# A change to a kernel

A Trainium2 kernel in raw Bass. Each change is traced through the code before it is run; then its result is given, and at the end why.

## The inputs

From the reference program:

~~~python
D_MODEL = 1024
BATCH = 1
SEQ = 256
DEPTH = 2
CHUNK = 64
N_MEM = 256
EPS = 1e-6
MEM_HEADS = 4
MEM_HEAD_DIM = 64
MEM_WIDTH = MEM_HEADS * MEM_HEAD_DIM
MAIN_WIDTH = D_MODEL - MEM_WIDTH
GLA_HEADS = 4
GLA_KEY_WIDTH = MAIN_WIDTH // 2
GLA_DK = GLA_KEY_WIDTH // GLA_HEADS
GLA_DV = MAIN_WIDTH // GLA_HEADS
GLA_GATE_RANK = 16
GLA_GATE_TAU = 16.0
FOX_HEADS = 12
FOX_HEAD_DIM = MAIN_WIDTH // FOX_HEADS
FOX_QBLOCK = 128
D_FF = 2816
N_EXPERTS = 8
TOP_K = 2
N_A_LAYERS = DEPTH // 2
N_B_LAYERS = DEPTH - N_A_LAYERS
N_DENSE = (DEPTH + 1) // 2
N_MOE = DEPTH // 2
A_IN_WIDTH = 2 * GLA_KEY_WIDTH + 2 * MAIN_WIDTH + GLA_GATE_RANK + MEM_WIDTH
B_IN_WIDTH = MAIN_WIDTH + MEM_WIDTH
KV_WIDTH = 2 * MAIN_WIDTH + FOX_HEADS
kernel_name = 'hybrid_gla_fox_yoco_moe_encoder'
_drawn_inputs = setup_inputs
def setup_inputs(seed: int = 0) -> dict:
    key = jax.random.key(seed)
    ks = jax.random.split(key, 24)
    f32 = jnp.float32
    def nrm(k, shape, fan_in):
        return jax.random.normal(k, shape, f32) * (fan_in ** -0.5)
    def gain(k, shape):
        return 1.0 + 0.02 * jax.random.normal(k, shape, f32)
    return {
        'x': jax.random.normal(ks[0], (BATCH, SEQ, D_MODEL), f32),
        'mem': jax.random.normal(ks[1], (BATCH, N_MEM, D_MODEL), f32),
        'norm_mix': gain(ks[2], (DEPTH, D_MODEL)),
        'norm_mem': gain(ks[3], (DEPTH, D_MODEL)),
        'norm_ffn': gain(ks[4], (DEPTH, D_MODEL)),
        'norm_kv': gain(ks[5], (D_MODEL,)),
        'norm_final': gain(ks[6], (D_MODEL,)),
        'w_in_a': nrm(ks[7], (N_A_LAYERS, D_MODEL, A_IN_WIDTH), D_MODEL),
        'w_gla_gate2': nrm(ks[8], (N_A_LAYERS, GLA_GATE_RANK, GLA_KEY_WIDTH), GLA_GATE_RANK),
        'b_gla_gate2': 0.01 * jax.random.normal(ks[9], (N_A_LAYERS, GLA_KEY_WIDTH), f32),
        'gla_onorm': gain(ks[10], (N_A_LAYERS, GLA_DV)),
        'w_in_b': nrm(ks[11], (N_B_LAYERS, D_MODEL, B_IN_WIDTH), D_MODEL),
        'w_kv': nrm(ks[12], (D_MODEL, KV_WIDTH), D_MODEL),
        'b_forget': 3.0 + 0.5 * jax.random.normal(ks[13], (FOX_HEADS,), f32),
        'w_mem_kv': nrm(ks[14], (DEPTH, D_MODEL, 2 * MEM_WIDTH), D_MODEL),
        'w_out': nrm(ks[15], (DEPTH, MAIN_WIDTH + MEM_WIDTH, D_MODEL), MAIN_WIDTH + MEM_WIDTH),
        'w_ff_gate': nrm(ks[16], (N_DENSE, D_MODEL, D_FF), D_MODEL),
        'w_ff_up': nrm(ks[17], (N_DENSE, D_MODEL, D_FF), D_MODEL),
        'w_ff_down': nrm(ks[18], (N_DENSE, D_FF, D_MODEL), D_FF),
        'w_router': nrm(ks[19], (N_MOE, D_MODEL, N_EXPERTS), D_MODEL),
        'w_moe_gate': nrm(ks[20], (N_MOE, N_EXPERTS, D_MODEL, D_FF), D_MODEL),
        'w_moe_up': nrm(ks[21], (N_MOE, N_EXPERTS, D_MODEL, D_FF), D_MODEL),
        'w_moe_down': nrm(ks[22], (N_MOE, N_EXPERTS, D_FF, D_MODEL), D_FF),
    }
def setup_inputs(seed=0):
    import zlib
    import numpy as np
    out = dict(_drawn_inputs(seed))
    spreads = {}
    factors = {'norm_mem': 3.531,
     'norm_kv': 3.634,
     'norm_final': 20.676,
     'b_gla_gate2': 13.149,
     'gla_onorm': 3.046,
     'norm_ffn': 2.976}
    for name, (base, spread) in spreads.items():
        noise = np.random.default_rng([zlib.crc32(name.encode()), seed]).standard_normal(out[name].shape)
        drawn = base * np.exp(spread * noise) if base else spread * noise
        out[name] = __import__('jax').numpy.asarray(drawn.astype(out[name].dtype))
    for name, factor in factors.items():
        out[name] = (out[name] * factor).astype(out[name].dtype)
    return out
~~~

## The kernel

This version passes the check below. Parts that the changes do not touch are left out, as marked.

~~~python
import concourse.bass as bass
from concourse import mybir
from contextlib import ExitStack
import numpy as np
F32 = mybir.dt.float32
F32R = mybir.dt.float32r
I32 = mybir.dt.int32
U32 = mybir.dt.uint32
ALU = mybir.AluOpType
ACT = mybir.ActivationFunctionType
AX = mybir.AxisListType.X
P = 128
D = 1024
KC = D // P
S = 256
TB = S // P
EPS = 1e-6
MAIN = 768
MEMW = 256
MH, MD = 4, 64
GH, DK, DV = 4, 96, 192
RANK = 16
CHUNK = 64
LEVELS = 6
FH, FD = 12, 64
DFF = 2816
FC = 256
NF = DFF // FC
NE = 8
CAP = 128
UNIT = 4096
DOWN = 2048
NBODY = 2 * NF
TURNS = NE // 2
GU_SLOTS = (0, 1, 2) * 6 + (0, 1, 0, 2)
GU_PARTS, D_PARTS = 4, 2
NEG = -1e30
def constant_columns():
    at, cols = {}, 0
    for name, n in (("ident", P), ("tri16", P), ("tri", P), ("ones", P), ("levels", LEVELS * P),
                    ("causal", 3 * P), ("slots", 2 * P), ("earlier", NE * NE), ("mhalf", 8)):
        at[name] = (cols, n)
        cols += n
    return at, cols
def constant_table():
    at, cols = constant_columns()
    c = np.zeros((P, cols), np.float32)
    i = np.arange(P)
    s, t = i[:, None], i[None, :]
    def put(name, value):
        c[:, at[name][0]:at[name][0] + at[name][1]] = value
    put("ident", s == t)
    put("tri16", ((s <= t) & (s // CHUNK == t // CHUNK)) / 16.0)
    put("tri", s <= t)
    put("ones", 1.0)
    put("levels", np.concatenate(
        [(s // (2 * h) == t // (2 * h)) & (s % (2 * h) < h) & (t % (2 * h) >= h)
# ... lines 58 to 64 stand in the diff
    return c
def early_jobs():
    names = [f"TX{i}" for i in range(4)] + ["GLR", "Z0", "Z1", "Q0", "Q1", "K0", "K1"]
    names += [f"TM{i}" for i in range(4)] + ["B0", "B1", "MQ", "KM0", "VM0"]
    names += ["L0_0", "L0_1", "V00", "V10", "L1_0", "L1_1", "V01", "V11", "L2_0", "L2_1"]
    names += ["KM1", "L3_0", "L3_1", "VM1", "L4_0", "L4_1", "SM0", "SM1", "L5_0", "L5_1"]
    names += ["SM2", "SM3", "L6_0", "L6_1", "KH0", "KH1", "R00", "R10", "R01", "R11"]
    names += [f"U{c}_{hp}" for c in range(3) for hp in range(2)]
    names += [f"PM{i}" for i in range(4)] + ["MV"]
    names += ["O00", "O01", "O10", "O11"]
    names += [f"TO{i}" for i in range(4)] + ["WA0", "WA1", "WB0", "WB1"]
    names += [f"TF{i}" for i in range(4)]
    jobs = [(n, i % 8) for i, n in enumerate(names)]
    jobs += [(f"Y{i}", i) for i in range(4)]
    for f in range(NF):
        jobs += [(f"G{f}_{b}", 4 + b) for b in range(TB)] + [(f"T{f}", 6 + f % 2)]
    names = [f"TK{i}" for i in range(4)] + ["FG", "FK0", "FK1", "FK2", "CC"]
    names += ["FV00", "FV10", "FV01", "FV11", "FQ0", "FQ1", "FQ2", "MQ1"]
    names += [f"N{i}" for i in range(4)]
    names += [f"S{h}" for h in range(FH)] + [f"PN{i}" for i in range(4)] + ["MW"]
    for h in range(FH):
        names += [f"PF{h}"] + ([f"FO{(h - 2) // 4}"] if h >= 2 and (h - 2) % 4 == 0 else [])
    names += [f"TP{i}" for i in range(4)] + ["XA0", "XA1", "XB0", "XB1"]
    names += [f"TR{i}" for i in range(4)] + ["RL", "POS", "CNT"]
    jobs += [(n, i % 8) for i, n in enumerate(names)]
    return jobs
def expert_jobs():
    jobs = []
    for u in range(2):
        jobs += [((u, f"D{half}"), half) for half in range(2)]
        for fc in range(NF):
            jobs += [((u, f"T{fc}"), 4)]
            jobs += [((u + 1, "G0") if fc == NF - 1 else (u, f"G{fc + 1}"), g_bank(NF * u + fc + 1))]
        jobs += [((u, "SC0"), 5), ((u, "SC1"), 6), ((u, "SC2"), 7), ((u, "SC3"), 5), ((u, "ST"), 6)]
        jobs += [((u + 1, "GH0"), 7), ((u + 1, "GH1"), 5), ((u + 1, "GL0"), 6), ((u + 1, "GL1"), 7)]
    return jobs
def g_bank(j):
    return 2 + j % 2
def program(nc, a, table, out):
    at, ncols = constant_columns()
    ctx = ExitStack()
    with ctx:
        base = (nc.sbuf_base + 63) // 64 * 64
        def place(name, at_, n, dt=F32):
            return nc.alloc_sbuf_tensor_at(name, [P, n], dt, offset=base + 4 * at_)[:, :]
        sems = {}
        def sem(name):
            if name not in sems:
                sems[name] = ctx.enter_context(nc.semaphore(name))
            return sems[name]
        X, CONST, SMALLS, ROW = 0, 2048, 4096, 4736
        XS, MIXED, HT, EXTRA = 5760, 7808, 9856, 11904
        RAW, SPLIT = 16104, 16104 + 4 * UNIT
        assert ncols <= 2048 and base + 4 * (SPLIT + 4 * UNIT + 2 * DOWN) <= nc.sbuf_usable_end
        consts = place("consts", CONST, ncols)
        x = place("x", X, TB * D).rearrange("p (b d) -> p b d", b=TB)
        xs = place("xs", XS, TB * D).rearrange("p (b d) -> p b d", b=TB)
        hT = place("hT", HT, KC * S).rearrange("p (c s) -> p c s", c=KC)
        mixed = place("mixed", MIXED, TB * D).rearrange("p (b d) -> p b d", b=TB)
        extra = place("extra", EXTRA, 4200)
        small = place("small", SMALLS, 640)
        gain_row = place("gain_row", ROW, D)
        raw = place("raw", RAW, 4 * UNIT).rearrange("p (s n) -> p s n", s=4)
        raw_down = raw[:, 3, :].rearrange("p (s n) -> p s n", s=2)
        arena = place("arena", SPLIT, 4 * UNIT + 2 * DOWN)
        gu_hi, gu_lo = ([place(f"gu_{n_}{i}", SPLIT + (2 * i + j) * UNIT, UNIT, F32R) for i in range(2)]
                        for j, n_ in enumerate(("hi", "lo")))
        down_hi, down_lo = (place(f"down_{n_}", SPLIT + 4 * UNIT + j * DOWN, DOWN, F32R)
                            for j, n_ in enumerate(("hi", "lo")))
        psum = [ctx.enter_context(nc.psum_tensor(f"bank{i}", [P, 512], F32)) for i in range(8)]
        counts = place("counts", SMALLS + 600, 16)
        over = place("over", SMALLS + 616, 2, I32)
        class Carve:
            def __init__(self, base):
                self.base, self.n = base, 0
            def __call__(self, n, at=None):
                lo = self.n if at is None else at
                self.n = lo + n
                assert self.n <= self.base.shape[1], (self.n, self.base.shape)
                return self.base[:, lo:lo + n]
        def const(name):
            lo, n = at[name]
            return consts[:, lo:lo + n]
        ident = const("ident")
# ... lines 149 to 194 left out
        e_xT = [[t_.rearrange("p (c s) -> p c s", c=KC) for t_ in split_tile(f"expert_xT{i}", hi_at, lo_at, KC * CAP)]
                for i, (hi_at, lo_at) in enumerate(((HT, HT + KC * CAP), (ROW, CONST + at["levels"][0])))]
        assert KC * CAP <= at["levels"][1] + at["causal"][1] and KC * CAP <= D
# ... lines 198 to 200 left out
        e_sg, e_h = place("expert_silu", at_, FC), place("expert_h", at_ + FC, FC)
        e_hT = [t_.rearrange("p (j t) -> p j t", j=2) for t_ in split_tile("expert_hT", at_ + 512, at_ + 768, 2 * CAP)]
        perm = place("perm", at_ + 1024, TB * CAP).rearrange("p (b s) -> p b s", b=TB)
        perm_r = place("perm_r", at_ + 1280, TB * CAP, F32R).rearrange("p (b s) -> p b s", b=TB)
        scat = place("scat", at_ + 1536, S, F32R).rearrange("p (b t) -> p b t", b=TB)
        slot_gate = place("slot_gate", SMALLS + 624, 2)[:, 0:1]
# ... lines 207 to 250 left out
        def filled(eng, name):
            b, n = fill[name]
            eng.wait_ge(sem(f"bank{b}_full"), n)
        def read(eng, name):
            b, n = fill[name]
            eng.wait_ge(sem(f"bank{b}_read"), n)
        def free(eng, name):
            b, n = fill[name]
            if n > 1:
                eng.wait_ge(sem(f"bank{b}_read"), n - 1)
# ... lines 261 to 272 left out
        def count_filled(eng, count):
            eng.wait_ge(sem(f"bank{count[0]}_full"), count[1])
        def count_read(eng, count):
            eng.wait_ge(sem(f"bank{count[0]}_read"), count[1])
        def e_filled(eng, T, u, name):
            count_filled(eng, e_count(T, u, name))
        def e_read(eng, T, u, name):
            count_read(eng, e_count(T, u, name))
        def e_free(eng, T, u, name):
            count_read(eng, e_count(T, u, name, less=1))
        def e_place(u, name):
            return next(b for (v_, n_), (b, _) in e_fill.items() if n_ == name and (v_ - u) % 2 == 0)
# ... lines 285 to 287 left out
            return sem(f"bank{e_place(u, name)}_full")
        def e_read_sem(name, u=0):
            return sem(f"bank{e_place(u, name)}_read")
        def chunk_done(eng, T, j):
            u, fc = divmod(j, NF)
            if fc == NF - 1:
                e_filled(eng, T, u, "D1")
            else:
                n = T[1] + TURNS * T[0]
                eng.wait_ge(sem("expert_chunks"), n * (2 * (NF - 1)) + ((NF - 1) * u + fc + 1))
        def chunk_no(n, j):
            return n * NBODY + (NF + j)
        def cols(wt, lo, hi):
            return wt.rearrange("(p c) n -> p c n", c=KC)[:, :, lo:hi]
        w_in_a, w_in_b = a["w_in_a"][0], a["w_in_b"][0]
        GLA_UNITS = [
            ("gates", 0, cols(w_in_a, 2304, 2576), "MQ"),
            ("q", 1, cols(w_in_a, 0, 384), "Q1"),
            ("k", 2, cols(w_in_a, 384, 768), "K1"),
            ("mem0", 3, cols(a["w_mem_kv"][0], 0, 512), "VM0"),
            ("v0", 1, cols(w_in_a, 768, 1152), "V10"),
            ("v1", 2, cols(w_in_a, 1152, 1536), "V11"),
            ("mem1", 0, cols(a["w_mem_kv"][1], 0, 512), "VM1"),
            ("r0", 3, cols(w_in_a, 1536, 1920), "R10"),
            ("r1", 1, cols(w_in_a, 1920, 2304), "R11"),
            ("out0a", 2, cols(a["w_out"][0], 0, 512), "WA1"),
            ("out0b", 0, cols(a["w_out"][0], 512, 1024), "WB1"),
        ]
        FOX_UNITS = [
            ("fk0", 0, cols(a["w_kv"], 0, 384), "FK1"),
            ("fk1", 1, cols(a["w_kv"], 384, 768), "FK2"),
            ("fv0", 2, cols(a["w_kv"], 768, 1152), "FV10"),
            ("fv1", 3, cols(a["w_kv"], 1152, 1536), "FV11"),
            ("fq0", 0, cols(w_in_b, 0, 384), "FQ1"),
            ("fq1", 1, cols(w_in_b, 384, 768), "FQ2"),
            ("fmq", 2, cols(w_in_b, 768, 1024), "MQ1"),
            ("out1a", 3, cols(a["w_out"][1], 0, 512), "XA1"),
            ("out1b", 2, cols(a["w_out"][1], 512, 1024), "XB1"),
        ]
        DENSE_GU = [(1 + f_) % 3 for f_ in range(NF)]
        arrived, unit_slot, loaded = {}, {}, [0] * 4
        for name, s_, _, _ in GLA_UNITS:
            loaded[s_] += 16
            arrived[name], unit_slot[name] = loaded[s_], s_
        for f_ in range(NF):
            loaded[DENSE_GU[f_]] += 32
            arrived[f"gu{f_}"] = loaded[DENSE_GU[f_]]
        for name, s_, _, _ in FOX_UNITS:
            loaded[s_] += 16
            arrived[name], unit_slot[name] = loaded[s_], s_
        DENSE_DOWN = [16 * (f_ // 2 + 1) for f_ in range(NF)]
        down_loaded = [16 * len(range(s_, NF, 2)) for s_ in range(2)]
        def weights(eng, name):
            s_ = unit_slot[name]
            eng.wait_ge(sem(f"raw{s_}_loaded"), arrived[name])
            src = next(u[2] for u in GLA_UNITS + FOX_UNITS if u[0] == name)
            return piece(raw[:, s_, :], 0, KC, src.shape[2])
        def piece(slot, lo, nc_, n):
            return slot[:, lo:lo + nc_ * n].rearrange("p (c n) -> p c n", c=nc_)
        def gu_arrived(eng, n, j):
            s_ = GU_SLOTS[j]
            eng.wait_ge(sem(f"raw{s_}_loaded"), n * (32 * GU_SLOTS.count(s_)) + (loaded[s_] + 32 * GU_SLOTS[:j + 1].count(s_)))
            return raw[:, s_, :]
        def dense_gu_arrived(eng, fc):
            eng.wait_ge(sem(f"raw{DENSE_GU[fc]}_loaded"), arrived[f"gu{fc}"])
        def down_arrived(eng, n, j):
            s_ = j % 2
            eng.wait_ge(sem(f"down{s_}_loaded"), n * (16 * NF) + (down_loaded[s_] + 16 * (j // 2 + 1)))
            return raw_down[:, s_, :]
        def fox_head_done(eng, h):
            if h % 4 == 3:
                filled(eng, f"FO{h // 4}")
            else:
                eng.wait_ge(sem("fox_heads"), 3 * (h // 4) + h % 4 + 1)
        SMALL = 16 * 16
# ... lines 363 to 369 stand in the diff
        def _(sp):
            def unit(name, s_, src):
                n = src.shape[2]
                sp.dma_start(piece(raw[:, s_, :], 0, KC, n), src).then_inc(sem(f"raw{s_}_loaded"), 16)
            def gate_up(s_, wg, wu):
                for i, src in enumerate((wg, wu)):
                    sp.dma_start(piece(raw[:, s_, :], 2048 * i, KC, FC), src).then_inc(sem(f"raw{s_}_loaded"), 16)
            def down(s_, wd):
                sp.dma_start(raw_down[:, s_, :].rearrange("p (j n) -> p j n", j=2), wd).then_inc(sem(f"down{s_}_loaded"), 16)
            LAG = 2
            def dense_downs(f_):
                return {0: [0], 1: [], 2: [], NF - 1: [NF - 3, NF - 2, NF - 1]}.get(f_, [f_ - LAG])
            last = {}
            for name, s_, src, job in GLA_UNITS:
                if s_ in last:
                    filled(sp, last[s_])
                unit(name, s_, src)
                last[s_] = job
            wg, wu, wd = a["w_ff_gate"][0], a["w_ff_up"][0], a["w_ff_down"][0]
            for f_ in range(NF):
                s_ = DENSE_GU[f_]
                if f_ < 3:
                    filled(sp, last[s_])
                else:
                    sp.wait_ge(sem("gu_split"), GU_PARTS * (f_ - 2))
                gate_up(s_, cols(wg, f_ * FC, (f_ + 1) * FC), cols(wu, f_ * FC, (f_ + 1) * FC))
                for i in dense_downs(f_):
                    if i == 0:
                        filled(sp, last[3])
                    elif i >= 2:
                        sp.wait_ge(sem("down_split"), D_PARTS * (i - 1))
                    down(i % 2, wd[i * FC:(i + 1) * FC, :].rearrange("(p j) n -> p j n", j=2))
            last = {}
            for name, s_, src, job in FOX_UNITS:
                if s_ in last:
                    filled(sp, last[s_])
                elif s_ == 3:
                    sp.wait_ge(sem("down_split"), D_PARTS * NF)
                else:
                    was = max(f_ for f_ in range(NF) if DENSE_GU[f_] == s_)
                    sp.wait_ge(sem("gu_split"), GU_PARTS * (was + 1))
                unit(name, s_, src)
                last[s_] = job
            def expert_gate_up(e, j):
                lo = (j % NF) * FC
                gate_up(GU_SLOTS[j], *(a[wt][0, bass.ds(e, 1), :, lo:lo + FC].rearrange("a (p c) n -> (a p) c n", c=KC)
                                       for wt in ("w_moe_gate", "w_moe_up")))
            def expert_down(e, j):
                lo = (j % NF) * FC
                down(j % 2, a["w_moe_down"][0, bass.ds(e, 1), lo:lo + FC, :].rearrange("a (p j) n -> (a p) j n", j=2))
            AHEAD = 3
            def load_gate_up(n, t_, j, first):
                s_ = GU_SLOTS[j]
                if not first:
                    was = max(i for i in range(j - NBODY, j) if GU_SLOTS[i] == s_)
                    sp.wait_ge(sem("gu_split"), (chunk_no(n, was) + 1) * GU_PARTS)
                else:
                    filled(sp, last[s_])
                expert_gate_up(t_ * 2 + j // NF, j)
            def load_down(n, t_, j, first=False):
                if not first or j >= 2:
                    sp.wait_ge(sem("down_split"), (chunk_no(n, j - 2) + 1) * D_PARTS)
                elif j == 0:
                    filled(sp, last[3])
                expert_down(t_ * 2 + j // NF, j)
            def experts(k):
                n = TURNS * k
                if k > 0:
                    sp.wait_ge(sem("final_gain_loaded"), 16)
                load_gate_up(n, 0, 0, k == 0)
                load_down(n, 0, 0, k == 0)
                load_gate_up(n, 0, 1, k == 0)
                load_gate_up(n, 0, 2, k == 0)
                def turn(t_, final):
                    n = t_ + TURNS * k
# ... lines 445 to 472 left out
        def _(act):
# ... lines 474 to 480 left out
            def split_high(src, dst, parts, done, which=None):
                n = src.shape[1] // parts
# ... lines 483 to 675 left out
            def tokens(dst, *counts_):
                for i, count in enumerate(counts_):
                    count_filled(act, count)
                    nc.scalar.activation(dst[:, 4 * i:4 * i + 4, :].rearrange("p c s -> p (c s)"), psum[count[0]][:, 0:4 * CAP],
                                         ACT.Copy).then_inc(sem(f"bank{count[0]}_read"), 1)
            def silu(count):
                count_filled(act, count)
                nc.scalar.activation(e_sg[0:CAP, :], psum[count[0]][0:CAP, 0:FC], ACT.Silu).then_inc(sem("expert_silu"), 1)
            def outputs(*counts_):
                for half, count in enumerate(counts_):
                    count_filled(act, count)
                    nc.scalar.activation(e_y[0][0:CAP, 512 * half:512 * half + 512], psum[half][0:CAP, :], ACT.Copy,
                                         scale=slot_gate[0:CAP, :]).then_inc(sem("y_high"), 1)
            def experts(k):
                def turn(t_, final):
                    T, n = (k, t_), t_ + TURNS * k
                    for j in range(NBODY):
# ... lines 693 to 700 left out
                        nc.scalar.activation(e_hT[0][:, :, :].rearrange("p j t -> p (j t)"), e_bank(f"T{fc}")[:, 0:2 * CAP],
                                             ACT.Copy).then_inc(sem("hT_high"), 1)
                        if fc == 4:
                            e_filled(act, T, u, "ST")
                            nc.scalar.activation(scat[0:CAP, :, :].rearrange("p b t -> p (b t)"), e_bank("ST")[0:CAP, 0:S], ACT.Copy)
                            nc.scalar.activation(slot_gate[0:CAP, :], e_bank("ST")[0:CAP, S:S + 1], ACT.Copy).then_inc(e_read_sem("ST"), 1)
# ... lines 707 to 731 left out
        def _(pool):
            pool.dma_start(consts[:, :], table).then_inc(sem("table_loaded"), 16)
# ... lines 734 to 749 left out
            half = const("mhalf")
            for name in ("x", "mem", "gla", "ffn0", "kv", "ffn1", "final"):
                pool.wait_ge(sem(f"mean_{name}"), 1)
                dst, src = (o_rstd, o_mean) if name == "gla" else (rstd[name], mean[name])
                nc.gpsimd.tensor_tensor(dst, src, half[:, 0:dst.shape[1]], ALU.pow).then_inc(sem(f"rstd_{name}"), 1)
        @block.vector
        def _(dve):
# ... lines 757 to 761 left out
            def evacuate(name, outs_ins):
                filled(dve, name)
                for o, i, sc in outs_ins:
                    last = nc.vector.tensor_copy(o, i) if sc is None else nc.vector.tensor_scalar(o, i, sc, None, ALU.mult)
                last.then_inc(read_sem(name), 1)
            def normed(name, src, dst, key):
                dve.wait_ge(sem(f"squares_{name}"), 2)
                nc.vector.tensor_scalar(mean[name], square[name], 1.0 / D, EPS, ALU.mult, ALU.add).then_inc(sem(f"mean_{name}"), 1)
                dve.wait_ge(sem(f"rstd_{name}"), 1)
                for b in range(TB):
                    nc.vector.tensor_scalar(dst[:, b, :], src[:, b, :], rstd[name][:, b:b + 1], None,
                                            ALU.mult).then_inc(sem(key), 1)
# ... lines 774 to 791 left out
            nc.vector.scalar_tensor_tensor(ez, zz, -1.0, zz, ALU.mult, ALU.min).then_inc(sem("gate_abs"), 1)
# ... lines 793 to 802 left out
            def level_diff(n):
                half = CHUNK // 2 >> n
                bh, dh = halves(bT, half), halves(decay, half)
                mid = bh[:, :, 1, 0:1].to_broadcast([DK, S * GH // (2 * half), half])
                nc.vector.tensor_tensor(dh[:, :, 1, :], bh[:, :, 1, :], mid, ALU.subtract)
                nc.vector.tensor_tensor(dh[:, :, 0, :], mid, bh[:, :, 0, :], ALU.subtract).then_inc(sem("decay_diff"), 1)
            def level_prod(n):
# ... lines 810 to 816 left out
                nc.vector.tensor_tensor(ph[:, :, 1, :], dh[:, :, 1, :], halves(qT, half)[:, :, 1, :], ALU.mult)
                nc.vector.tensor_tensor(ph[:, :, 0, :], dh[:, :, 0, :], halves(kT, half)[:, :, 0, :],
                                        ALU.mult).then_inc(sem("level_ready"), 1)
                dve.wait_ge(sem("level_ready"), n + 1)
            def level_mask(n):
                for b in range(TB):
                    filled(dve, f"L{n}_{b}")
                    src = bank(f"L{n}_{b}")[:, :].rearrange("s (h t) -> s h t", h=GH)
                    keep = ident if n == LEVELS else const("levels")[:, n * P:(n + 1) * P]
                    keep = keep.unsqueeze(1)
                    if n == 0:
                        ins = nc.vector.tensor_tensor(scoreT[:, b], src, keep.to_broadcast([P, GH, P]), ALU.mult)
                    else:
                        ins = nc.vector.copy_predicated(scoreT[:, b], keep.bitcast(U32).to_broadcast([P, GH, P]), src)
                    ins.then_inc(read_sem(f"L{n}_{b}"), 1)
                    read(dve, f"L{n}_{b}")
            def mem_max(layer, name, i):
# ... lines 834 to 837 left out
                nc.vector.tensor_scalar(part, part, -1.0, None, ALU.mult).then_inc(sem("mem_max"), 1)
# ... lines 839 to 868 left out
            nc.vector.tensor_tensor(by_chunk, blast[0:DK, :].unsqueeze(2).to_broadcast([DK, S * GH // CHUNK, CHUNK]),
# ... lines 870 to 872 left out
            nc.vector.tensor_tensor(prod[0][0:DK, :], decay[0:DK, :], qT[0:DK, :], ALU.mult).then_inc(sem("query_prod"), 1)
            dve.wait_ge(sem("key_exp"), 1)
            filled(dve, "L5_1")
            nc.vector.tensor_tensor(prod[1][0:DK, :], bT[0:DK, :], kT[0:DK, :], ALU.mult).then_inc(sem("key_prod"), 1)
            for c in range(3):
                for i in range(2):
# ... lines 879 to 885 left out
                    else:
                        for j in range(2):
                            h = 2 * i + j
                            ins = nc.vector.scalar_tensor_tensor(
                                state[0:DK, c, h, :], state[0:DK, c - 1, h, :], alast[0:DK, 4 * h + c:4 * h + c + 1],
                                bank(name)[0:DK, 192 * j:192 * j + 192], ALU.mult, ALU.add)
                    ins.then_inc(read_sem(name), 1)
                read(dve, f"U{c}_1")
            def memory_values(layer, name, scores):
# ... lines 895 to 898 left out
                for b in range(TB):
                    last = nc.vector.tensor_tensor(
                        mixed[:, b, MAIN:D].rearrange("p (h n) -> p h n", h=MH),
                        bank(name)[:, 256 * b:256 * b + 256].rearrange("p (h n) -> p h n", h=MH),
                        inv[:, b, :].unsqueeze(2).to_broadcast([P, MH, MD]), ALU.mult)
# ... lines 904 to 908 left out
            nc.vector.tensor_scalar(o_mean, o_sq, 1.0 / DV, EPS, ALU.mult, ALU.add).then_inc(sem("mean_gla"), 1)
            dve.wait_ge(sem("rstd_gla"), 1)
            read(dve, "R11")
            for b in range(TB):
                for i in range(2):
                    for h in (2 * i, 2 * i + 1):
                        part = mixed[:, b, DV * h:DV * (h + 1)]
                        last = nc.vector.scalar_tensor_tensor(part, bank(f"O{b}{i}")[:, DV * (h % 2):DV * (h % 2) + DV],
                                                              o_rstd[:, 4 * b + h:4 * b + h + 1], part, ALU.mult, ALU.mult)
# ... lines 918 to 920 left out
            def split_low(src, hi_, lo_, parts, what, count, which=None):
                n = src.shape[1] // parts
# ... lines 923 to 934 left out
            for n_, half in (("WA", 0), ("WB", 1)):
                for b in range(TB):
                    add_to_stream(f"{n_}{b}", b, half)
            read(dve, "WB1")
            normed("ffn0", x, xs, "ffn0_ready")
            for i in range(4):
                filled(dve, f"TF{i}")
                dve.wait_ge(sem("dense_x_high"), i + 1)
                for (lo_, src, gain), (hi_, _, _) in zip(two_chunks(f"TF{i}", d_xT[1], "ffn0", i), two_chunks(f"TF{i}", d_xT[0], "ffn0", i)):
                    last = nc.vector.scalar_tensor_tensor(lo_, src, gain, hi_.bitcast(F32), ALU.mult, ALU.subtract)
# ... lines 945 to 948 left out
            def dense_product(fc, b):
# ... lines 950 to 952 left out
                nc.vector.tensor_tensor(d_h[:, b, :], d_sg[:, b, :], bank(f"G{fc}_{b}")[:, FC:2 * FC],
                                        ALU.mult).then_inc(read_sem(f"G{fc}_{b}"), 1)
# ... lines 955 to 981 left out
            nc.vector.tensor_tensor(fzb, bank("FG")[:, 0:24].rearrange("p (b h) -> p b h", b=TB),
                                    bf.unsqueeze(1).to_broadcast([P, TB, FH]), ALU.add).then_inc(read_sem("FG"), 1)
            read(dve, "FG")
            nc.vector.scalar_tensor_tensor(fe, fz, -1.0, fz, ALU.mult, ALU.min).then_inc(sem("forget_abs"), 1)
# ... lines 986 to 994 left out
            for h in range(FH):
                filled(dve, f"S{h}")
                nc.vector.tensor_tensor(logits[:, h, :], bank(f"S{h}")[:, 0:384], const("causal"),
                                        ALU.add).then_inc(read_sem(f"S{h}"), 1)
                if h % 4 == 3:
# ... lines 1000 to 1004 left out
                    nc.vector.tensor_scalar(part, part, -1.0, None, ALU.mult).then_inc(sem("fox_max"), 1)
# ... lines 1006 to 1009 left out
            def fox_values(g_):
                filled(dve, f"FO{g_}")
                for b in range(TB):
                    last = nc.vector.tensor_tensor(
                        mixed[:, b, 256 * g_:256 * g_ + 256].rearrange("p (h n) -> p h n", h=4),
                        bank(f"FO{g_}")[:, 256 * b:256 * b + 256].rearrange("p (h n) -> p h n", h=4),
                        fi[:, b, 4 * g_:4 * g_ + 4].unsqueeze(2).to_broadcast([P, 4, FD]), ALU.mult)
# ... lines 1017 to 1032 left out
            for n_, half in (("XA", 0), ("XB", 1)):
                for b in range(TB):
                    add_to_stream(f"{n_}{b}", b, half)
            read(dve, "XB1")
            dve.wait_ge(sem("squares_ffn1"), 2)
            nc.vector.tensor_scalar(mean["ffn1"], square["ffn1"], 1.0 / D, EPS, ALU.mult, ALU.add).then_inc(sem("mean_ffn1"), 1)
            dve.wait_ge(sem("rstd_ffn1"), 1)
            for b in range(TB):
                nc.vector.scalar_tensor_tensor(xs[:, b, :], x[:, b, :], rstd["ffn1"][:, b:b + 1], gain_row,
                                               ALU.mult, ALU.mult).then_inc(sem("ffn1_ready"), 1)
# ... lines 1043 to 1055 left out
            for b in range(TB):
                mine = lg[:, b, :].unsqueeze(2).to_broadcast([P, NE, NE])
                other = lg[:, b, :].unsqueeze(1).to_broadcast([P, NE, NE])
                nc.vector.tensor_tensor(gt, other, mine, ALU.is_gt)
                link(nc.vector.tensor_tensor(eq, other, mine, ALU.is_equal))
                link(nc.vector.tensor_tensor(eq, eq, const("earlier").rearrange("p (e o) -> p e o", e=NE), ALU.mult))
# ... lines 1062 to 1067 left out
            link(nc.vector.tensor_tensor(ex[:, :, :], ex[:, :, :], sel[:, :, :], ALU.mult))
            link(nc.vector.reduce_sum(den, ex[:, :, :], AX))
            link(nc.vector.reciprocal(rden, den))
            nc.vector.tensor_tensor(gate[:, :, 0:NE], ex[:, :, :], rden.unsqueeze(2).to_broadcast([P, TB, NE]), ALU.mult)
            filled(dve, "POS")
            nc.vector.tensor_tensor(pos[:, :, 0:NE], bank("POS")[:, 0:16].rearrange("p (b e) -> p b e", b=TB), sel[:, :, :],
                                    ALU.mult).then_inc(read_sem("POS"), 1)
            read(dve, "POS")
            link(nc.vector.tensor_scalar(pos[:, :, 0:NE], pos[:, :, 0:NE], -1.0, None, ALU.add))
            filled(dve, "CNT")
            nc.vector.reduce_max(counts[0:1, 0:1], bank("CNT")[0:1, 0:8], AX).then_inc(read_sem("CNT"), 1)
            read(dve, "CNT")
            nc.vector.tensor_copy(over[0:1, 0:1], counts[0:1, 0:1]).then_inc(sem("overflow_known"), 1)
            def build(e, k):
                slots = const("slots")[:, CAP * k:CAP * (k + 1)]
                for dst in (perm, perm_r):
                    for b in range(TB):
                        last = nc.vector.tensor_scalar(dst[:, b, :], slots, pos[:, b, bass.ds(e, 1)], None, ALU.is_equal)
                last.then_inc(sem("perm_built"), 1)
            def tokens(dst, *counts_):
                for i, count in enumerate(counts_):
                    count_filled(dve, count)
                    nc.vector.tensor_copy(dst[:, 4 * i:4 * i + 4, :].rearrange("p c s -> p (c s)"),
                                          psum[count[0]][:, 0:4 * CAP]).then_inc(sem(f"bank{count[0]}_read"), 1)
            def product(n_silu, count):
                dve.wait_ge(sem("expert_silu"), n_silu)
                nc.vector.tensor_tensor(e_h[0:CAP, :], e_sg[0:CAP, :], psum[count[0]][0:CAP, FC:2 * FC],
                                        ALU.mult).then_inc(sem(f"bank{count[0]}_read"), 1)
            def outputs(n_high):
                for half in range(2):
                    dve.wait_ge(sem("y_high"), n_high + (half + 1))
                    at_ = slice(512 * half, 512 * half + 512)
                    nc.vector.scalar_tensor_tensor(e_y[1][0:CAP, at_], psum[half][0:CAP, :], slot_gate[0:CAP, :],
                                                   e_y[0][0:CAP, at_].bitcast(F32), ALU.mult,
                                                   ALU.subtract).then_inc(sem(f"bank{half}_read"), 1)
            def scattered(counts_, parts=(0, 1, 2, 3)):
                for q, count in zip(parts, counts_):
                    b, half = divmod(q, 2)
                    count_filled(dve, count)
                    part = x[:, b, 512 * half:512 * half + 512]
                    nc.vector.tensor_tensor(part, part, e_bank(f"SC{q}")[:, :], ALU.add).then_inc(e_read_sem(f"SC{q}"), 1)
            def experts(k):
                def turn(t_, final):
                    T, n = (k, t_), t_ + TURNS * k
                    for j in range(NBODY):
                        u, fc = divmod(j, NF)
                        ahead2 = None if final and j + 2 >= NBODY else ((n, j + 2) if j + 2 < NBODY else (n + 1, j + 2 - NBODY))
                        def gu_low(which):
                            if ahead2:
                                m_, i = ahead2
                                split_low(raw[:, GU_SLOTS[i], :], gu_hi[i % 2], gu_lo[i % 2], GU_PARTS, "gu",
                                          chunk_no(m_, i) * GU_PARTS, which)
                        if fc == 0:
                            outputs(n * 4 + (2 * k + 2 * u))
                        split_low(raw_down[:, j % 2, :], down_hi, down_lo, D_PARTS, "down", chunk_no(n, j) * D_PARTS)
                        dve.wait_ge(sem("hT_high"), n * NBODY + (j + 1))
                        nc.vector.tensor_tensor(e_hT[1][:, :, :].rearrange("p j t -> p (j t)"), e_bank(f"T{fc}")[:, 0:2 * CAP],
                                                e_hT[0][:, :, :].rearrange("p j t -> p (j t)").bitcast(F32),
                                                ALU.subtract).then_inc(e_read_sem(f"T{fc}"), 1)
                        gu_low((0, 1))
                        if fc in (2, 3):
                            parts = (2 * fc - 4, 2 * fc - 3)
                            scattered([e_count(T, u, f"SC{q}") for q in parts], parts)
                        if not (final and u == 1):
                            if fc == 4:
                                e_filled(dve, T, u, "ST")
                                build(t_ * 2 + (u + 1), k)
                            if fc == 7:
                                tokens(e_xT[(u + 1) % 2][1], e_count(T, u + 1, "GL0"), e_count(T, u + 1, "GL1"))
                        gu_low((2, 3))
                        if not (final and j == NBODY - 1):
                            e_filled(dve, T, u, f"T{fc}")
                            product(n * NBODY + (j + 2), e_count(T, (j + 1) // NF, f"G{(j + 1) % NF}"))
                if k == 0:
                    filled(dve, "TR3")
                    dve.wait_ge(sem("x_split"), 2)
                else:
                    count_filled(dve, around[0]["SC3"])
                    count_read(dve, around[0]["SC3"])
                for t_ in (*e_y, scat[:, :, :].rearrange("p b t -> p (b t)")):
                    last = nc.vector.tensor_scalar(t_, consts[:, 0:t_.shape[1]], 0.0, None, ALU.mult)
                nc.vector.memset(slot_gate, 0.0)
                last = nc.vector.memset(e_h, 0.0)
                last.then_inc(sem("scatter_cleared"), 1)
                build(0, k)
                if k > 0:
                    for j in range(2):
                        split_low(raw[:, GU_SLOTS[j], :], gu_hi[j], gu_lo[j], GU_PARTS, "gu", chunk_no(TURNS * k, j) * GU_PARTS)
                tokens(e_xT[0][1], around[k]["GL0"], around[k]["GL1"])
                product(TURNS * k * NBODY + 1, around[k]["G0"])
                with dve.Fori(0, TURNS - 1) as t_:
                    turn(t_, False)
                turn(TURNS - 1, True)
                outputs((TURNS * (k + 1)) * 4 + 2 * k)
                scattered([around[k][f"SC{q}"] for q in range(4)])
                dve.wait_ge(sem("final_gain_loaded"), 16 * (k + 1))
            experts(0)
            overflow(dve, lambda: experts(1))
            nc.vector.memset(counts[0:1, 8:16], 0.0).then_inc(sem("y_done"), 1)
            dve.wait_ge(sem("squares_final"), 2)
            nc.vector.tensor_scalar(mean["final"], square["final"], 1.0 / D, EPS, ALU.mult, ALU.add).then_inc(sem("mean_final"), 1)
            dve.wait_ge(sem("rstd_final"), 1)
            for b in range(TB):
                nc.vector.scalar_tensor_tensor(xs[:, b, :], x[:, b, :], rstd["final"][:, b:b + 1], final_gain,
                                               ALU.mult, ALU.mult).then_inc(sem("out_ready"), 1)
        @block.tensor
        def _(pe):
            mm = nc.tensor.matmul
            def by_chunk(tile, b, c):
                return tile[:, b, :].rearrange("t (p c) -> t c p", c=KC)[:, c, :]
            def tok(b):
                return slice(b * P, (b + 1) * P)
            def transposes(prefix, src):
                for i in range(4):
                    name = f"{prefix}{i}"
                    free(pe, name)
                    for j in range(2):
                        for b in range(TB):
                            last = nc.tensor.transpose(bank(name)[:, (2 * j + b) * P:(2 * j + b + 1) * P],
                                                       by_chunk(src, b, 2 * i + j), ident)
                    last.then_inc(full_sem(name), 1)
            def project(name, groups):
                free(pe, name)
                for o, lhs, rhs in groups:
                    for c in range(KC):
                        last = mm(o, lhs(c), rhs(c), start=(c == 0), stop=(c == KC - 1))
                last.then_inc(full_sem(name), 1)
            def tokens_by(name, b, src, wt, lo, n, at_=0):
                project(name, [(bank(name)[:, at_:at_ + n], lambda c: src[:, c, tok(b)], lambda c: wt[:, c, lo:lo + n])])
            def columns_by(name, src, wt, los, n):
                project(name, [(bank(name)[0:n, 256 * j:256 * j + 256], lambda c, lo=lo: wt[:, c, lo:lo + n],
                                lambda c: src[:, c, :]) for j, lo in enumerate(los)])
            pe.wait_ge(sem("table_loaded"), 16)
            pe.wait_ge(sem("xs_ready"), 2)
            transposes("TX", xs)
            for i in range(4):
                read(pe, f"TX{i}")
            wgm = weights(pe, "gates")
            columns_by("GLR", hT, wgm, [0], RANK)
            pe.wait_ge(sem("small_loaded"), SMALL)
            read(pe, "GLR")
            for b in range(TB):
                free(pe, f"Z{b}")
                mm(bank(f"Z{b}")[:, 0:384], glrT[0:RANK + 1, tok(b)], w2[0:RANK + 1, :], start=True,
                   stop=True).then_inc(full_sem(f"Z{b}"), 1)
            for n_ in ("q", "k"):
                wt = weights(pe, n_)
                for i in range(2):
                    columns_by(f"{n_.upper()}{i}", hT, wt, [DK * 2 * i, DK * (2 * i + 1)], DK)
            pe.wait_ge(sem("mem_ready"), 2)
            transposes("TM", mixed)
            pe.wait_ge(sem("log_gates"), 1)
            for i in range(2):
                free(pe, f"B{i}")
                for j in range(2):
                    for b in range(TB):
                        lo = DK * (2 * i + j)
                        last = mm(bank(f"B{i}")[0:DK, 256 * j + P * b:256 * j + P * b + P], la_v[:, b, lo:lo + DK],
                                  const("tri16"), start=True, stop=True)
                last.then_inc(full_sem(f"B{i}"), 1)
            columns_by("MQ", hT, wgm, [16, 144], P)
            for i in range(4):
# ... lines 1230 to 1330 left out
            def output_projection(prefix, units):
                for unit_, n_ in zip(units, "AB"):
                    wt = weights(pe, unit_)
                    for b in range(TB):
                        tokens_by(f"{prefix}{n_}{b}", b, hT, wt, 0, 512)
# ... lines 1336 to 1403 left out
            mm(bank("CC")[0:FH, 0:P], fl[:, 0, :], const("tri"), start=True, stop=True)
            mm(bank("CC")[0:FH, P:2 * P], fl[:, 0, :], const("ones"), start=True, stop=False)
            mm(bank("CC")[0:FH, P:2 * P], fl[:, 1, :], const("tri"), start=False, stop=True).then_inc(full_sem("CC"), 1)
# ... lines 1407 to 1462 left out
            mm(bank("POS")[:, 0:NE], const("tri"), sel[:, 0, :], start=True, stop=True)
            mm(bank("POS")[:, NE:2 * NE], const("ones"), sel[:, 0, :], start=True, stop=False)
            mm(bank("POS")[:, NE:2 * NE], const("tri"), sel[:, 1, :], start=False, stop=True).then_inc(full_sem("POS"), 1)
            free(pe, "CNT")
            for b in range(TB):
                last = mm(bank("CNT")[0:1, 0:NE], const("ones")[:, 0:1], sel[:, b, :], start=(b == 0), stop=(b == 1))
            last.then_inc(full_sem("CNT"), 1)
            def gather(parts, n_built):
                pe.wait_ge(sem("perm_built"), n_built)
                for name, count in parts:
                    src, i = e_x["HL".index(name[1])], int(name[2])
                    count_read(pe, count)
                    for c in range(4):
                        for b in range(TB):
                            last = mm(psum[count[0]][:, CAP * c:CAP * (c + 1)], by_chunk(src, b, 4 * i + c), perm_r[:, b, :],
                                      start=(b == 0), stop=(b == 1))
                    last.then_inc(sem(f"bank{count[0]}_full"), 1)
            def scatter(parts):
                for q, count in parts:
                    b, half = divmod(q, 2)
                    count_read(pe, count)
                    for i in range(2):
                        last = mm(psum[count[0]][:, :], scat[0:CAP, b, :], e_y[i][0:CAP, 512 * half:512 * half + 512],
# ... lines 1486 to 1490 left out
            def up(n, j, count, chunks):
# ... lines 1492 to 1494 left out
                for c in chunks:
                    last = three(psum[count[0]][0:CAP, :].rearrange("p (a n) -> p a n", a=2),
# ... lines 1497 to 1499 left out
            def experts(k):
                def turn(t_, final):
                    T, n = (k, t_), t_ + TURNS * k
                    for j in range(NBODY):
# ... lines 1504 to 1514 left out
                        for i in range(2):
                            last = nc.tensor.transpose(e_bank(f"T{fc}")[:, CAP * i:CAP * (i + 1)], e_h[0:CAP, i::2],
                                                       ident[0:CAP, 0:CAP])
# ... lines 1518 to 1522 left out
                        for half in range(2):
                            if fc == 0:
                                e_free(pe, T, u, f"D{half}")
                            for i in range(2):
                                last = three(psum[half][0:CAP, :], [t_[:, i, :] for t_ in e_hT],
# ... lines 1528 to 1535 left out
                        if fc == 3:
                            e_free(pe, T, u, "ST")
                            for b in range(TB):
                                nc.tensor.transpose(e_bank("ST")[0:CAP, P * b:P * b + P], perm[:, b, :], ident)
                            for b in range(TB):
                                last = mm(e_bank("ST")[0:CAP, S:S + 1], perm[:, b, :], gate[:, b, bass.ds(t_ * 2 + u, 1)],
# ... lines 1542 to 1547 left out
                pe.wait_ge(sem("scatter_cleared"), k + 1)
                gather([(name, former(around[k][name])) for name in PARTS], NE * k + 1)
                for half in range(2):
                    count_read(pe, former(around[k][f"D{half}"]))
                    mm(psum[half][0:CAP, :], scat[:, 0, :], e_y[0][:, 512 * half:512 * half + 512], start=True,
# ... lines 1553 to 1566 left out
def kernel(**inputs):
# ... lines 1568 to 1571 left out
    for name in _INS:
        arr = np.ascontiguousarray(inputs[name])
        arrays[f"in_{name}"] = arr
        args[name] = nc.dram_tensor(f"in_{name}", arr.shape, mybir.dt.from_np(arr.dtype), kind="ExternalInput").ap()
    arrays["in_table"] = constant_table()
    table = nc.dram_tensor("in_table", arrays["in_table"].shape, F32, kind="ExternalInput").ap()
# ... lines 1578 to 1580 left out
~~~

## The check

Each version is built for the chip and then run in the instruction-level simulator with its race detector on. The run must end, and the outputs must be finite and agree with the reference within bounds. A version can fail by a data race, a semaphore race, a deadlock, NaN or inf, wrong values, a read of memory that it has not written, or a refusal by the build. The simulator fills memory that was never written with NaN and refuses most reads of bytes that still belong to an earlier tile. The race detector takes semaphore waits and drains, with what follows from them, as order. Queue order serves between TensorE's matmuls and transposes, except in the row-tile case below; on another engine it does not order a compute instruction's write after an earlier compute instruction's read, whatever the distance. It also counts as data races, when nothing orders them, two engines on one PSUM bank and 32-partition quadrant, reads included; two matmuls from different row tiles of one tiling mode into one bank and quadrant; and two Pool instructions in which different Q7 cores both read or both write the same 16 partitions, the cores being counted from each operand's start partition. A wait on an engine's compute instruction covers its earlier compute instructions. Most reads of SBUF or PSUM bytes last written under another tensor's name are refused, padding included.

## Change 1, to the kernel above

~~~diff
--- before.py
+++ after.py
@@ -58,7 +58,7 @@
          for h in (CHUNK // 2 >> n for n in range(LEVELS))], axis=1))
     later = np.where(t <= s, 0.0, NEG)
     put("causal", np.concatenate([later, 0.0 * later, later], axis=1))
-    put("slots", np.arange(2 * P)[None, :])
+    i_ = np.arange(2 * P); put("slots", np.where(i_ >= P, i_ - P + 40, np.where(i_ < 40, i_, -5))[None, :])
     e = np.arange(NE)
     put("earlier", (e[None, :] < e[:, None]).reshape(1, -1))
     put("mhalf", -0.5)
@@ -363,7 +363,7 @@
         def overflow(eng, second_pass):
             eng.wait_ge(sem("overflow_known"), 1)
             most = eng.value_load(over[0:1, 0:1], min_val=0, max_val=S)
-            with eng.If(most > CAP):
+            with eng.If(most > 40):
                 second_pass()
         block = ctx.enter_context(nc.Block())
         @block.sync
~~~

### Trace

1. Hunk 1 rewrites the 256 values of the `slots` constant. Columns 0..39 hold 0..39, columns 40..127 hold -5, and columns 128..255 hold 40..167. Shape and place are unchanged. Hunk 2 alters the branch in `overflow`: the second pass now runs when `most > 40` instead of `most > CAP`. It touches the paths of every engine that calls `overflow`, and no allocation.

2. Are the slot values right? `build` compares `slots = const("slots")[:, CAP * k:CAP * (k + 1)]` with `pos`. `pos` is multiplied by `sel` and then lowered by 1, so an unselected token holds -1 and a selected one 0, 1, 2 and so on. The value -5 matches neither, so perm columns 40..127 are zero in pass 0. Pass 1 matches 40..167. Positions 0..39 and 40..167 do not overlap, so each token is added once while counts stay at or below 168. With 256 tokens and top 2 of 8 the average load is 64, so 168 is ample. The arithmetic closes.

3. Does the second pass run? The eight counts sum to 512, so the largest is at least 64. Hence `most > 40` is true with any inputs. Under `most > CAP` the largest count had to exceed 128, twice the mean, so `experts(1)` was unlikely to run before. Its code must be walked as new.

4. Do the DVE counts carry into k = 1?
   - `y_high`: four per turn over four turns plus two at the end is 18. The first wait of pass 1 is 4*4 + 2*1 + 1 = 19, which agrees.
   - `perm_built`: one initial build and seven in the turns give 8. PE waits `NE * k + 1` = 9, the first build of pass 1.
   - `expert_silu`: one initial and 87 later products give 88. Pass 1 waits `TURNS * k * NBODY + 1` = 89.
   - `gu_split`: the 11 dense and 88 expert chunks end at 99, and `chunk_no(4, 0)` = 88 + 11 = 99.
   
   All agree.

5. Do the loads carry? At k = 1, `load_gate_up` for j = 0 searches `range(-22, 0)`. The slot sequence ends 0, 1, 0, 2, so slot 0 was last used at i = -2. It waits for (99 - 2 + 1) * 4 = 392 increments, which pass 0 supplies. `load_down` at j = 0 likewise waits for (99 - 2 + 1) * 2 = 196. The raw count for n = 4 uses `n * (32 * GU_SLOTS.count(s_))`, consistent with four turns. These close. The body of `around` is left out and is not judged.

6. Does `slots` itself survive pass 0? The columns are ident 0, tri16 128, tri 256, ones 384, levels 512, causal 1280, slots 1664. The low half of `expert_xT1` starts at `CONST + at["levels"][0]` and is KC*CAP = 1024 wide, so it covers table columns 512..1535. Slots at 1664..1919 and ident at 0..127 are untouched.

7. Step 6 raises another question: does pass 1 read columns 512..1535 as `consts`? The clearing loop does: `for t_ in (*e_y, scat[...])` with `nc.vector.tensor_scalar(t_, consts[:, 0:t_.shape[1]], 0.0, None, ALU.mult)`. The `e_y` declarations are left out, but `e_y[0][0:CAP, 512 * half:512 * half + 512]` at half 1 reaches column 1023, so the width is at least 1024. The source therefore includes consts columns 512..1023.

8. Who wrote those bytes last? In pass 0 at u = 0, fc = 7, `tokens(e_xT[(u + 1) % 2][1], ...)` writes `e_xT[1][1]`, made by `split_tile(f"expert_xT{i}", hi_at, lo_at, KC * CAP)` with the low place at CONST+512. It repeats in each turn, the last at t_ = 3. At k = 0 the clearing loop ran before any such write, so consts still owned the bytes. At k = 1 nothing printed rewrites the table: the Pool's DMA stands once, at the start. The read names `consts`, while the bytes were last written under the `expert_xT1` name. The check refuses exactly that. The values are finite and times zero give zero, so the arithmetic would survive, but the ownership rule does not ask that.

9. Is the clearing itself ordered? DVE waits `count_filled` and `count_read` on `around[0]["SC3"]`, after PE's last read of `e_y` and `scat`. ACT's reads of `slot_gate` were covered by the earlier `y_high` waits. No race is met there first.

10. Weighing: the slot split and the counters hold, and the second pass certainly runs. Its first DVE work reads 512 table columns that pass 0 overwrote as `expert_xT1`. This is met on every schedule, before any wrong value could reach the output. The forecast is a refused read of another tile's bytes. The remaining doubt is whether the simulator's ownership tracking reaches this alias.

Verdict before the run: it reads memory that it has not written, or goes out of bounds (chance of passing: 22 in 100).

### Result

The version read memory that it had not written, or went out of bounds.

~~~text
RuntimeError: Attempt to read data for sbuf tensor consts_49 (id: 6) accessed memory that's potentially conflicting with
  - expert_xT1_lo_78 (line 109, 
~~~

## Trying a fix

Steps 7 and 8 found this: the message, cut after "line 109", names `consts_49` as read and `expert_xT1_lo_78` as conflicting. The clearing needs a finite source no expert tile overlays. Column 0 of `ident`, broadcast, serves both passes without new ordering; no other printed place shares the slip.

~~~diff
--- before.py
+++ after.py
@@ -1146,5 +1146,5 @@
                     count_read(dve, around[0]["SC3"])
                 for t_ in (*e_y, scat[:, :, :].rearrange("p b t -> p (b t)")):
-                    last = nc.vector.tensor_scalar(t_, consts[:, 0:t_.shape[1]], 0.0, None, ALU.mult)
+                    last = nc.vector.tensor_scalar(t_, consts[:, 0:1].to_broadcast([P, t_.shape[1]]), 0.0, None, ALU.mult)
                 nc.vector.memset(slot_gate, 0.0)
                 last = nc.vector.memset(e_h, 0.0)
~~~

Only table column 0 is now read, which lies below the overlaid columns 512 to 1535 and stays `consts` in both passes; destinations, widths, zeros and semaphore counts are unchanged. The broadcast of a two-dimensional slice is new here, though the kernel broadcasts other operands alike. The larger doubt is the second pass beyond this line, whose left-out loads and waits have not been shown to run. Passing is somewhat more likely than not. Chance of passing: 66 in 100.

The patched version passed the check.

The pass confirms that column 0 of the table is a source the second pass may read, and that nothing behind this line fails the check; the patched version was not run on a chip. It cures the fault: the overlaid columns are no longer read, the same zeros are written, and no wait, overlap or part of the change is given up. Hunk 1 was not run without hunk 2.

## Why change 1 failed

The check decides the case: most reads of bytes last written under another tensor's name are refused, this `tensor_scalar` read among them, and its multiplication by 0.0 does not lift that.

The clearing lines stand in the passing kernel. There the k = 0 read precedes any write of the expert tile, and that kernel's pass suggests `most > CAP` was false, so the k = 1 read was not reached.

A chip would likely be unharmed: whether the read meets the table's values or the tile's, they are finite, and a finite value times 0.0 is zero. There the patch would write the same zeros; what it removes is the need for the leftovers to be finite. That is from the code, not run.

The trace in hindsight. The forecast was right, and by the true cause; steps 7 and 8 decided it, and both hold. The recount agrees: 18 then 19 for `y_high`, 8 then 9 for `perm_built`, 88 then 89 for `expert_silu`, chunk 99, waits of 392 and 196. Step 7's width of `e_y` rested on a left-out declaration, inferred from printed indexing; the tile width of steps 6 and 8 rests on the printed call of `split_tile`, whose body is left out. Step 9 leans on `around`, whose body is also left out and which step 5 sets aside unjudged. The result settles the closing doubt of step 10: the simulator does track this alias. The patched version's pass fits the counts of steps 4 and 5.

To carry over. When a changed condition makes once-skipped code run, list every tensor it reads and check whether those bytes were last written under another tensor's name, even where the value read is multiplied by zero.
